# A change to a kernel

A Trainium2 kernel in raw Bass. Each change is traced through the code before it is run; then its result is given, and at the end why.

## The inputs

From the reference program:

~~~python
D_MODEL = 1024
BATCH = 1
SEQ = 256
DEPTH = 2
PLE_DIM = 256
HEAD_DIM = 128
MIX_WIDTH = D_MODEL
N_HEADS_A = MIX_WIDTH // (2 * HEAD_DIM)
A_QK_DIM = HEAD_DIM // 2
A_V_DIM = HEAD_DIM
N_HEADS_B = MIX_WIDTH // (2 * HEAD_DIM)
N_HEADS_C = MIX_WIDTH // HEAD_DIM
ROPE_THETA = 500000.0
ROPE_FRACTION = 4
QBLK = 128
DILATED_PATTERNS = ((128, 1), (512, 4), (2048, 16))
FORGET_BIAS_INIT = 2.0
RMS_EPS = 1e-6
N_EVEN = (DEPTH + 1) // 2
N_ODD = DEPTH // 2
A_QK_WIDTH = N_HEADS_A * 2 * A_QK_DIM
A_V_WIDTH = N_HEADS_A * A_V_DIM
B_WIDTH = N_HEADS_B * HEAD_DIM
EVEN_IN = 2 * A_QK_WIDTH + A_V_WIDTH + 3 * B_WIDTH + N_HEADS_B + MIX_WIDTH
ODD_IN = 4 * MIX_WIDTH
GRID_W = 64
CTX_LEN = 256
HEAD_DIM_2 = 64
A_HEADS = (D_MODEL // HEAD_DIM_2) // 2
A_KV_HEADS = 2
A_WIDTH = A_HEADS * HEAD_DIM_2
B_HEADS = (D_MODEL // HEAD_DIM_2) // 2
B_WIDTH_2 = B_HEADS * HEAD_DIM_2
DECAY_LORA = 64
ICLR_LORA = 64
GATE_LORA = 128
C_HEADS = D_MODEL // HEAD_DIM_2
C_KV_HEADS = 4
def setup_inputs(seed=0):
    out = dict(first_inputs(seed))
    for name, value in second_inputs(seed + 1).items():
        if name != "x":
            out[name + "_2"] = value
    return out
def setup_inputs(seed=0):
    import zlib
    import numpy as np
    out = dict(_drawn_inputs(seed))
    spreads = {}
    factors = {'norm_g': 4.308,
     'b_forget': 64.0,
     'qn_a': 8.0,
     'kn_a': 8.0,
     'qn_b': 8.0,
     'kn_b': 8.0,
     'lam_q1': 8.0,
     'lam_q2': 2.767,
     'subln_g': 8.0,
     'qn_c': 8.0,
     'kn_c': 8.0,
     'b_mod_2': 11.476,
     'q_gain_2': 64.0,
     'k_gain_2': 64.0,
     'rwkv_w2_2': 5.659,
     'rwkv_a0_2': 3.381,
     'rwkv_a2_2': 2.744,
     'rwkv_k_k_2': 64.0,
     'rwkv_k_a_2': 59.576,
     'rwkv_gn_w_2': 64.0,
     'rwkv_gn_b_2': 64.0,
     'sink_2': 177.449,
     'ctx_2': 5.187,
     'c_ctx_2': 5.608,
     'ffn_in_2': 4.73,
     'ffn_out_2': 4.756,
     'rwkv_r_k_2': 8.0,
     'odd_w_in_2': 8.0,
     'odd_w_out_2': 8.0}
    for name, (base, spread) in spreads.items():
        noise = np.random.default_rng([zlib.crc32(name.encode()), seed]).standard_normal(out[name].shape)
        drawn = base * np.exp(spread * noise) if base else spread * noise
        out[name] = __import__('jax').numpy.asarray(drawn.astype(out[name].dtype))
    for name, factor in factors.items():
        out[name] = (out[name] * factor).astype(out[name].dtype)
    return out
~~~

## The kernel

This version passes the check below. Parts that the changes do not touch are left out, as marked.

~~~python
from contextlib import ExitStack
import numpy as np
import concourse.bass as bass
from concourse import mybir
ALU = mybir.AluOpType
ACT = mybir.ActivationFunctionType
F32 = mybir.dt.float32
F32R = mybir.dt.float32r
I32 = mybir.dt.int32
AX_X = mybir.AxisListType.X
P = 128
D = 1024
KC = D // P
SEQ = 256
CTX = 256
TOK = SEQ + CTX
COLS = 256
TILE = KC * COLS
RING = 3
BANKS = 8
# ... lines 21 to 26 stand in the diff
LAGS_LATE, JOIN_LATE = (0, 2, 4), 5
LAGS_ENTRY, SUM_AT, SECOND_AT = (0, 0, 4), 4, 2
PAIR_LAG = 2
AHEAD = 3
D_FF = 2816
FFC = D_FF // P
# ... lines 33 to 138 left out
    at, out = 0, {}
# ... lines 140 to 144 left out
    for layer in range(2):
# ... lines 146 to 176 left out
        self.slot, self.taken = 0, 0
# ... lines 178 to 184 left out
MIXERS = ({"name": "w_in_even", "out": "w_out_even", "v": (4, 5, 10, 11), "z": (12, 13, 14, 15),
# ... lines 186 to 188 left out
def mixer_halves(layer):
    mixer = MIXERS[layer]
    halves = [("v", tile, m, j) for j, tile in enumerate(mixer["v"]) for m in range(2)]
    for q_tile, k_tile, q, k in mixer["heads"]:
        halves += [("heads", q_tile, m, q + m) for m in range(2)] + [("heads", k_tile, m, k + m) for m in range(2)]
    return halves + [("z", tile, m, 2 * j + m) for j, tile in enumerate(mixer["z"]) for m in range(2)]
# ... lines 195 to 238 left out
    for at, item in enumerate(main + [("none", 0)]):
# ... lines 240 to 259 left out
        self.flat, self.tok, self.gain, self.dim, self.scale, self.rope = flat, tok, gain, dim, scale, rope
def weight_order():
    order = []
# ... lines 263 to 272 left out
        for kind, tile, m, _ in mixer_halves(layer):
# ... lines 274 to 296 left out
    return kind in ("split", "mixed") and tok == TOK
# ... lines 298 to 303 left out
class Half:
    def __init__(self, kind, tile, m, k0, nk, c):
        self.kind, self.tile, self.m, self.k0, self.nk, self.c = kind, tile, m, k0, nk, c
def ffn_halves(order, n):
    halves = []
    for at, (name, which, j) in enumerate(order):
# ... lines 310 to 316 left out
def blend_halves(order, layer):
    halves = []
    for name, j in BLENDS[layer]:
        at = order.index((name, 0, j))
        if name == "w_in_a" and j == 2:
            halves.append(Half("k", at, 0, 0, KC, 0))
        elif name == "w_in_a":
            halves += [Half("q", at, m, 0, KC, 2 * j + m) for m in range(2)]
        elif name == "w_in_r":
            halves += [Half("shift", at, m, 0, KC, 2 * j + m) for m in range(2) if 2 * j + m < 15]
# ... lines 327 to 332 stand in the diff
class Turns:
    def __init__(self):
        self.n = 0
    def next(self):
        self.n += 1
        return (self.n - 1) % BANKS, (self.n - 1) // BANKS
class Tally:
    def __init__(self):
        self.seen = {}
    def __call__(self, name, more):
        before = self.seen.get(name, 0)
        self.seen[name] = before + more
        return before
def build(nc, ins, out):
    order = weight_order()
    with ExitStack() as ctx:
        def sb(name, shape, dt=F32, stack=ctx):
            return stack.enter_context(nc.sbuf_tensor(name, shape, dt))
        sems = {}
        def sem(name):
            if name not in sems:
                sems[name] = ctx.enter_context(nc.semaphore(name))
            return sems[name]
        psum = [ctx.enter_context(nc.psum_tensor(f"bank{b}", [P, 512], F32)) for b in range(BANKS)]
        bank_full = [sem(f"bank_full{b}") for b in range(BANKS)]
        bank_free = [sem(f"bank_free{b}") for b in range(BANKS)]
        slot_loaded = [sem(f"slot_loaded{r}") for r in range(RING)]
        x = sb("x", [P, KC, TOK])
        with ExitStack() as own:
            hn = sb("hn", [P, KC, TOK], F32, own)
        w_hi = sb("w_hi", [P, SPLITS, KC, P], F32R)
        w_lo = sb("w_lo", [P, SPLITS, KC, P], F32R)
# ... lines 365 to 382 left out
        def const(name):
# ... lines 384 to 389 left out
        def phase(name, shapes, stack=None):
            if stack is not None:
                return {n: sb(f"{name}_{n}", s, dt, stack) for n, (s, dt) in shapes.items()}
            with ExitStack() as own:
                return phase(name, shapes, own)
        f = lambda *s: ([P, *s], F32)
# ... lines 396 to 406 stand in the diff
            common = phase("mix", {"const": f(two_n), "small": f(s2_n), "o": f(KC, TOK)}, stack)
            ph3 = phase("rec", {"r": f(4, TOK), "k": f(4, TOK), "v": f(4, TOK), "lora": f(3, TOK), "temps": f(8, TOK),
                                "own": f(4, 2 * TOK), "more": f(8, TOK), "bt1": f(4, TOK),
                                "vt": f(4, 512), "total": f(2, 2, 4, 4)})
            ph2 = phase("mix_in", {"before": f(15, TOK), "x_hi": parts_of_x, "x_lo": parts_of_x, "w_hi": parts_of_w, "w_lo": parts_of_w,
                                   "q": f(4, TOK), "k": f(1, TOK), "v": f(4, P), "pT": f(2, 512)})
# ... lines 413 to 423 left out
        ph5 = phase("ffn", {n: ([P, k, TOK], F32R) for n, k in (("x_hi", KC), ("x_lo", KC), ("h_hi", FFC), ("h_lo", FFC))})
        chunks_of = phase("ffn_in", {"below": f(2 * KC + FFC, TOK), "scaled": f(KC, TOK)})
        ffn_gate, ffn_hidden = sq2, rs2
        squares_of = [sq2[:, 0, :], sq2[:, 1, :], rs2[:, 0, :], rs2[:, 1, :]]
        squares = [squares_of[0]] + [squares_of[1 + (c - 1) % 3] for c in range(1, KC)]
# ... lines 429 to 434 stand in the diff
                return [ph5["h_hi"][:, k:k + 2, :].rearrange("p c (k m) -> p (c k) m", m=P) for k in (at, at + 2)]
            return w_hi[:, n % SPLITS], w_lo[:, n % SPLITS]
        def last_half(n):
# ... lines 438 to 464 left out
        def mixer_steps(layer):
# ... lines 466 to 468 left out
            for g, (_, _, q, k) in enumerate(MIXERS[layer]["heads"]):
                names, dim, rope = ("c", 128, "c") if layer else (("a", 64, "a") if g < 2 else ("b", 128, None))
# ... lines 471 to 651 left out
        def decays(hf):
            sums = [[("sums", d, hf, n) for n in range(5 + d)] for d in range(2)]
            products = [[("decay", d, hf, n) for n in range(6)] for d in range(2)]
# ... lines 655 to 664 left out
        def recurrence_order():
            sums, products = decays(0)
# ... lines 667 to 732 left out
        def _(pe):
# ... lines 734 to 741 left out
            def take_bank():
                b, use = turns.next()
                if use:
                    pe.wait_ge(bank_free[b], use)
                return psum[b], bank_full[b]
            done_tiles, last_product = [0], [0]
            def take_tile():
                n = tile_no[0]
                tile_no[0] += 1
                if done_tiles[0]:
                    b, use = last_product[0] % BANKS, last_product[0] // BANKS
                    pe.wait_ge(bank_full[b], use + 1)
                    pe.nop().then_inc(sem("tile_used"), done_tiles[0])
                    done_tiles[0] = 0
                pe.wait_ge(slot_loaded[n % RING], 16 * (n // RING + 1))
                return ring[n % RING]
            def release_tile(product=None):
                done_tiles[0] += 1
                last_product[0] = turns.n - 1 if product is None else product
            def first(mm):
                if done_tiles[0]:
                    mm.then_inc(sem("tile_used"), done_tiles[0])
                    done_tiles[0] = 0
# ... lines 765 to 814 left out
                pe.wait_ge(sem("normed"), tally.seen.get("normed", 0) - KC * (1 + later) + kc + 1)
# ... lines 816 to 823 left out
                    pe.wait_ge(sem("w_split"), b_w + c + 1)
# ... lines 825 to 841 left out
                            mm.then_inc(sem("w_used"), 1)
# ... lines 843 to 850 left out
                pe.wait_ge(sem("w_split"), out_base[0] + c + 1)
# ... lines 852 to 865 left out
                    mm.then_inc(sem("w_used"), 1)
                return pe.matmul(bank[:, 0:tok], low[:, kc, :], hi, start=False, stop=kc == KC - 1)
            out_base = []
            def project_parts(tok):
# ... lines 870 to 884 left out
                    pe.wait_ge(sem("w_split"), out_base[0] + c + 1)
# ... lines 886 to 888 left out
                def products(c, t, kc, begins):
                    high, low = mixed_half(0)(c)
# ... lines 891 to 897 left out
                        mm.then_inc(sem("w_used"), 1)
# ... lines 899 to 917 left out
            def rates(w, hf, ms):
                taken = [take_bank() for d in range(2)]
# ... lines 920 to 927 left out
            def blend(layer):
# ... lines 929 to 937 left out
                def k_and_values():
                    (bank, full), (v_bank, v_full) = take_bank(), take_bank()
                    keep_busy(bank, WARM_PARTED)
                    pe.wait_ge(sem("w_split"), b_w + 1)
# ... lines 942 to 946 left out
                    def chunk(n, to, half, cols, kc):
                        high, low = mixed_half(layer)(n)
# ... lines 949 to 955 left out
                            mm.then_inc(sem("w_used"), 1)
# ... lines 957 to 973 left out
                                    pe.wait_ge(sem("w_split"), b_w + 2)
# ... lines 975 to 977 left out
                def dense(n):
                    h = halves[n]
                    pe.wait_ge(sem("w_split"), b_w + n + 1)
# ... lines 981 to 985 left out
                    high, low = mixed_half(layer)(n)
# ... lines 987 to 994 left out
                            mm.then_inc(sem("w_used"), 1)
                        mm = pe.matmul(bank[:, :], low[:, kc, :], hi, start=False, stop=kc == KC - 1)
                    mm.then_inc(full, 1)
                def values():
                    w = take_tile()
                    taken = [take_bank() for _ in range(2)]
# ... lines 1001 to 1044 left out
            def head_norms(steps):
                b_sq = tally("qk_squares", sum(st.gain is not None for st in steps))
                b_n = tally("qk_normed", sum(st.rope is not None and st.gain is not None for st in steps))
# ... lines 1048 to 1095 left out
            def attention_pairs(us):
# ... lines 1097 to 1099 left out
                def step(i):
                    if i < n:
                        two = us[2 * i:2 * i + 2]
                        taken = [take_bank() for _ in two]
# ... lines 1104 to 1111 left out
                    if i >= lag + 1:
# ... lines 1113 to 1115 left out
                        for b, use in copied[j]:
                            pe.wait_ge(bank_free[b], use + 1)
# ... lines 1118 to 1126 left out
                    if lag <= i < n + lag:
# ... lines 1128 to 1130 left out
                        for e in range(2):
                            u = us[2 * j + e]
                            bank, full = take_bank()
                            copied[j].append(((turns.n - 1) % BANKS, (turns.n - 1) // BANKS))
                            for kt in range(u.keys // P):
                                mm = pe.transpose(bank[:, kt * P:(kt + 1) * P],
# ... lines 1137 to 1168 stand in the diff
                    wf = s1("w_f").rearrange("p (k c) -> p k c", c=4)
                    for kc in range(KC):
                        mm = pe.matmul(bank[0:4, 0:SEQ], wf[:, kc, :], hn[:, kc, 0:SEQ], start=kc == 0, stop=kc == KC - 1)
                    mm.then_inc(full, 1)
                for what, i in mixer_order(layer):
# ... lines 1174 to 1179 left out
                    elif what == "unit":
# ... lines 1181 to 1185 left out
                        if i == 3:
                            b, use = taken["v"]
                            pe.wait_ge(bank_free[b], use + 1)
                        scores(i)
            def leave(layer):
# ... lines 1191 to 1193 left out
                for c in range(KC):
                    bank, full = take_bank()
                    for kc in range(2):
                        mm = pe.matmul(bank[:, 0:SEQ], ple[:, kc, c * P:(c + 1) * P], pin[:, kc, :],
                                       start=kc == 0, stop=kc == 1)
                        if kc == 0:
# ... lines 1200 to 1239 stand in the diff
                    sum_squares(c, token_parts(SEQ, layer))
            def ffn(layer, which, tok):
                halves = halves_of[2 * layer + which]
                b_h, b_w = tally("hidden", FFC), tally("w_split", len(halves))
# ... lines 1244 to 1250 left out
                taken = [take_bank() for _ in range(2)]
                def enter(n):
                    if n == 2:
                        taken.append(take_bank())
                    pe.wait_ge(sem("w_split"), b_w + n + 1)
# ... lines 1256 to 1258 left out
                def chunk(n, t, cols, kc):
# ... lines 1260 to 1269 left out
                    if n and ends:
                        mm.then_inc(sem("w_used"), 1)
# ... lines 1272 to 1289 left out
                for n, h in enumerate(halves):
                    if n < begun or (ends and h.kind == "out" and h.c >= KC - 2):
                        continue
                    pe.wait_ge(sem("w_split"), b_w + n + 1)
# ... lines 1294 to 1326 left out
                            mm.then_inc(sem("w_used"), 1)
# ... lines 1328 to 1335 left out
                    pe.wait_ge(sem("w_split"), b_w + n + 1)
# ... lines 1337 to 1339 left out
                def products(n, t, kc, used):
# ... lines 1341 to 1348 left out
                        mm.then_inc(sem("w_used"), 1)
# ... lines 1350 to 1372 left out
            def recurrence():
# ... lines 1374 to 1400 left out
                def small(product, h, c):
# ... lines 1402 to 1415 left out
                def step(what, i, *more):
# ... lines 1417 to 1457 left out
                    if what == "products":
# ... lines 1459 to 1474 left out
                        taken = [take_bank() for d in range(2)]
# ... lines 1476 to 1506 left out
                    taken = [take_bank() for d in range(2)]
# ... lines 1508 to 1592 left out
        def _(act):
# ... lines 1594 to 1607 left out
                act.dma_start(ph1["pos_i"][:], ins["positions"]).then_inc(sem("one_in"), 16)
                act.dma_start(ph1["const"][:], ins["one"]).then_inc(sem("one_in"), 16)
                act.dma_start(ph1["small"][:], ins["small_one"]).then_inc(sem("one_in"), 16)
# ... lines 1611 to 1632 left out
                nc.scalar.activation(ph2["x_hi"][:, kc, 0:tok], ph2["o"][:, kc, 0:tok], ACT.Copy).then_inc(sem("o_hi_ready"), 1)
# ... lines 1634 to 1816 left out
            added = [0]
            def split_high(halves, n, used, place=split_half, private=EARLY, slots=SPLITS):
                h = halves[n]
                act.wait_ge(slot_loaded[h.tile % RING], 16 * (h.tile // RING + 1))
                if n >= slots + private:
                    act.wait_ge(sem("w_used"), used + n - slots + 1)
                nc.scalar.activation(place(n)[0][:, 0:h.nk, :], raw_half(h), ACT.Copy).then_inc(sem("w_hi_ready"), 1)
# ... lines 1824 to 1827 left out
                    act.wait_ge(sem("w_used"), used + n - LAST_SPLITS + 1)
                nc.scalar.activation(last_half(n)[0][:, 0:h.nk // 2], raw_last(h), ACT.Copy).then_inc(sem("w_hi_ready"), 1)
            def norm_stage(kind, which, tok, summed):
# ... lines 1831 to 1852 left out
                if kind in ("split", "mixed"):
# ... lines 1854 to 1856 left out
                    x_hi = (ph5 if kind == "split" else mixed[layer])["x_hi"]
# ... lines 1858 to 1875 left out
            def head_norms(steps, ready=None):
                def step(what, i):
# ... lines 1878 to 1881 left out
                    if what == "square":
                        if ready is not None:
                            b, use = ready(i)
                            act.wait_ge(bank_free[b], use + 1)
# ... lines 1886 to 1891 left out
            def attention(us):
# ... lines 1893 to 1895 left out
                def step(i):
                    if i < n:
                        b, use = turns.next()
                    if 2 <= i < n + 2:
                        u = us[i - 2]
                        bank, free = full_bank()
                        nc.scalar.activation(u.bufs["pT"][:, (i - 2) % 2, 0:u.width], bank[:, 0:u.width], ACT.Copy).then_inc(sem("pT_ready"), 1)
                        act.wait_ge(sem("pT_ready"), b_t + i - 1)
                        act.nop().then_inc(free, 1)
                    if i < n:
# ... lines 1906 to 1912 left out
                        last.then_inc(bank_free[b], 1)
                        act.wait_ge(bank_free[b], use + 1)
                        act.nop().then_inc(sem("exp_ready"), 1)
                    if i >= 3:
# ... lines 1917 to 1921 left out
                        nc.scalar.activation(u.dst, bank[p0:p0 + dv, 0:k * P].rearrange("p (k t) -> p k t", k=k),
                                             ACT.Copy).then_inc(free, 1)
                return step, came_out
            def attention_pairs(us):
# ... lines 1926 to 1928 left out
                def step(i):
                    taken = [turns.next() for _ in range(2)] if i < n else []
                    if i >= lag + 1:
# ... lines 1932 to 1937 left out
                        nc.scalar.activation(dst, src, ACT.Copy).then_inc(done, 1)
                    if lag <= i < n + lag:
                        for e in range(2):
                            u = us[2 * (i - lag) + e]
                            bank, free = full_bank()
                            nc.scalar.activation(u.bufs["pT"][:, e, 0:u.keys], bank[:, 0:u.keys], ACT.Copy).then_inc(free, 1)
                    for e, (b, _) in enumerate(taken):
# ... lines 1945 to 1947 left out
                        for k in range(u.parts):
                            last = nc.scalar.activation(u.bufs["p"][:, (2 * i + e) % slots, k * w:(k + 1) * w],
                                                        psum[b][:, k * w:(k + 1) * w], ACT.Exp, bias=stats[:, at, k:k + 1],
# ... lines 1951 to 1956 stand in the diff
                scores, came_out = attention(units)
                def source(i):
                    if i < 8:
# ... lines 1960 to 1967 stand in the diff
                        nc.scalar.activation(ph1["v"][:, m, c * COLS:(c + 1) * COLS], bank[:, 0:COLS], ACT.Copy).then_inc(free, 1)
                    elif kind == "heads":
                        nc.scalar.activation(ph1["q"][:, c, :], bank[:, 0:SEQ], ACT.Copy).then_inc(free, 1)
                    elif h <= SILU_AFTER[layer]:
                        nc.scalar.activation(ph1["z"][:, c, :], bank[:, 0:SEQ], ACT.Copy).then_inc(free, 1)
                        raw.append(h)
# ... lines 1974 to 1981 left out
                def forget():
# ... lines 1983 to 1988 left out
                    nc.scalar.activation(ph1["cum"][0:4, 1, :], ph1["cum"][0:4, 1, :], ACT.Ln, bias=1.0).then_inc(sem("forget_ln"), 1)
                def silu():
                    other_table()
                    b, use = evicted[raw[-1]]
                    act.wait_ge(bank_free[b], use + 1)
# ... lines 1994 to 1996 left out
                for what, i in mixer_order(layer):
# ... lines 1998 to 2005 left out
                    elif what == "silu":
                        silu()
                    elif what != "products":
# ... lines 2009 to 2019 stand in the diff
                    if c >= 4:
                        act.wait_ge(sem("square_added"), added[0] + c - 3)
                    if layer:
                        act.wait_ge(sem("ctx_in"), 16)
                        nc.scalar.activation(squares[c][:, SEQ:TOK], x[:, c, SEQ:TOK], ACT.Square)
                    nc.scalar.activation(squares[c][:, 0:SEQ], hn[:, c, 0:SEQ],
                                         ACT.Square).then_inc(sem("squares"), 2 if layer and c == KC - 1 else 1)
                    if c == KC - 1:
                        added[0] += ADDED
# ... lines 2029 to 2034 stand in the diff
                    nc.scalar.activation(ph1["gate"][:, c % 2, :], bank[:, 0:SEQ], ACT.Sigmoid).then_inc(free, 1)
                    if c == KC - 1:
# ... lines 2037 to 2040 left out
            def ffn(layer, which, tok):
                halves = halves_of[2 * layer + which]
                b_g, b_p, b_u = tally("gate_ready", FFC), tally("product_ready", FFC), tally("w_used", len(halves) - 1)
                other_table()
                act.wait_ge(sem("normed"), tally.seen["normed"])
# ... lines 2046 to 2050 left out
                for n, h in enumerate(halves):
# ... lines 2052 to 2059 left out
                    if h.kind == "gate":
                        bank, free = full_bank()
                        nc.scalar.activation(ffn_gate[:, h.c % 2, 0:tok], bank[:, 0:tok], ACT.Silu).then_inc(sem("gate_ready"), 1)
                        act.wait_ge(sem("gate_ready"), b_g + h.c + 1)
                        act.nop().then_inc(free, 1)
                    elif h.kind == "up":
                        turns.next()
                        act.wait_ge(sem("product_ready"), b_p + h.c + 1)
                        nc.scalar.activation(ph5["h_hi"][:, h.c, 0:tok], ffn_hidden[:, h.c % 2, 0:tok],
                                             ACT.Copy).then_inc(sem("hidden_hi"), 1)
# ... lines 2070 to 2082 left out
                if (layer, which) in ((0, 0), (0, 1)):
                    act.wait_ge(sem("w_used"), b_u + len(halves) - 2)
# ... lines 2085 to 2093 left out
            def fetch_two():
                act.dma_start(ph2["const"][:], ins["two"]).then_inc(sem("two_in"), 16)
                act.dma_start(ph2["small"][:], ins["small_two"]).then_inc(sem("two_in"), 16)
            def fetch_window():
                act.dma_start(ph4["const"][:], ins["win"]).then_inc(sem("window_in"), 16)
            def recurrence():
# ... lines 2100 to 2123 left out
                def step(d, what, i, *more):
# ... lines 2125 to 2147 left out
                    elif what == "inner":
                        lvl, one = more
# ... lines 2150 to 2200 left out
                act.wait_ge(sem("normed"), tally.seen.get("normed", 0))
# ... lines 2202 to 2211 left out
        def _(dve):
# ... lines 2213 to 2303 left out
            def split_low(halves, n, place=split_half):
                h = halves[n]
                if n == 0:
                    split_base[0] = tally("w_hi_ready", len(halves))
                dve.wait_ge(sem("w_hi_ready"), split_base[0] + n + 1)
                high, low = place(n)
                V.tensor_tensor(low[:, 0:h.nk, :], raw_half(h), high[:, 0:h.nk, :].bitcast(F32),
                                ALU.subtract).then_inc(sem("w_split"), 1)
# ... lines 2312 to 2318 left out
                                ALU.subtract).then_inc(sem("w_split"), 1)
# ... lines 2320 to 2334 left out
                                               ALU.mult, ALU.mult).then_inc(sem("normed"), 1)
# ... lines 2336 to 2343 left out
                    V.tensor_tensor(to["x_lo"][:, kc, cols], scaled[:, kc, cols], to["x_hi"][:, kc, cols].bitcast(F32),
                                    ALU.subtract).then_inc(sem("normed"), 1)
# ... lines 2346 to 2390 left out
                V.tensor_tensor(ph2["x_lo"][:, kc, 0:tok], ph2["o"][:, kc, 0:tok], ph2["x_hi"][:, kc, 0:tok].bitcast(F32),
                                ALU.subtract).then_inc(sem("o_split"), 1)
# ... lines 2393 to 2496 left out
            def gated_part(c, t):
# ... lines 2498 to 2502 left out
                added = V.scalar_tensor_tensor(x[:, c, cols], src, modv[:, layer, v, c, t:t + 1], x[:, c, cols], ALU.mult, ALU.add)
# ... lines 2504 to 2588 left out
            def attention_pairs(us):
# ... lines 2590 to 2602 left out
                def rescaled(i):
                    u, at = us[2 * i], 2 * i % 4
                    for b, use in read[i]:
                        dve.wait_ge(bank_free[b], use + 1)
# ... lines 2607 to 2613 left out
                def step(i):
# ... lines 2615 to 2618 left out
                    if i >= lag + 1:
                        u = us[2 * (i - lag - 1)]
                        if u.bufs is ph4:
# ... lines 2622 to 2624 left out
                            V.tensor_tensor(u.dst[1], src, u.dst[0].bitcast(F32), ALU.subtract).then_inc(free, 1)
# ... lines 2626 to 2631 left out
            def mixer(layer):
                halves, units = mixer_halves(layer), mixer_units(layer)
                norms = head_norms(mixer_steps(layer))
# ... lines 2635 to 2642 stand in the diff
                    if kind != "heads":
                        if m == 0:
                            beside[0] = side.take()
                        if beside[0] is not None:
                            modulate(beside[0], [2 * m, 2 * m + 1], ph1["products"])
# ... lines 2648 to 2654 left out
                    link(V.tensor_copy(ph1["pos"][:], ph1["pos_i"][:]))
                    for k, name in enumerate(("freq_a", "freq_c")):
                        cos, sin = ph1["rope"][:, 2 * k, :], ph1["rope"][:, 2 * k + 1, :]
                        link(V.tensor_scalar(sin, ph1["pos"][:], c1(name), None, ALU.mult))
                        link(V.tensor_scalar(ph1["turn"][:], sin, 1.0 / two_pi, magic, ALU.mult, ALU.add))
                        link(V.tensor_scalar(ph1["turn"][:], ph1["turn"][:], -magic, None, ALU.add))
                        for part in (hi, mid, lo):
                            link(V.scalar_tensor_tensor(sin, ph1["turn"][:], -part, sin, ALU.mult, ALU.add))
# ... lines 2663 to 2666 left out
                def forget():
                    turns.next()
                    dve.wait_ge(sem("forget_ln"), 1)
                    cum = ph1["cum"]
# ... lines 2671 to 2694 left out
                for g in range(KC // 2):
                    if 25 + 2 * g <= SILU_AFTER[layer]:
                        dve.wait_ge(sem("z_ready"), b_z + 2 * g + 2)
                    else:
# ... lines 2699 to 2701 left out
                        dve.wait_ge(bank_free[b], use + 1)
                    b, use = came_out[last_unit[g]]
                    dve.wait_ge(bank_free[b], use + 1)
                    o, z = (ph1[name][:, 2 * g:2 * g + 2, :] for name in ("o", "z"))
                    V.tensor_tensor(o, o, z, ALU.mult).then_inc(sem("gated"), 1)
            def leave(layer):
                b_u, b_x = tally("gate_used", KC), tally("x_embedded", KC)
                beside = [None]
                def products(c):
                    if c % 2 == 0:
# ... lines 2712 to 2727 stand in the diff
                    dve.wait_ge(sem("gate_used"), b_u + c + 1)
                    V.tensor_tensor(hn[:, c, 0:SEQ], hn[:, c, 0:SEQ], x[:, c, 0:SEQ], ALU.add).then_inc(sem("x_embedded"), 1)
                    products(c)
                dve.wait_ge(sem("x_embedded"), b_x + KC)
                for c in range(0, KC, 4):
                    link(V.tensor_copy(x[:, c:c + 4, 0:SEQ], hn[:, c:c + 4, 0:SEQ]))
            def ffn(layer, which, tok):
# ... lines 2735 to 2737 left out
                b_g, b_p, b_h = tally("gate_ready", FFC), tally("product_ready", FFC), tally("hidden_hi", FFC)
                def hidden_low(c):
                    dve.wait_ge(sem("hidden_hi"), b_h + c + 1)
                    V.tensor_tensor(ph5["h_lo"][:, c, 0:tok], ffn_hidden[:, c % 2, 0:tok],
                                    ph5["h_hi"][:, c, 0:tok].bitcast(F32), ALU.subtract).then_inc(sem("hidden"), 1)
                for n, h in enumerate(halves):
# ... lines 2744 to 2762 left out
                    elif h.kind == "up":
                        bank, free = full_bank()
                        dve.wait_ge(sem("gate_ready"), b_g + h.c + 1)
# ... lines 2766 to 2788 left out
            def recurrence():
# ... lines 2790 to 2823 left out
                def update(i, kind, d, lvl):
                    inverse = kind == "inverse"
                    parity = d if inverse else 1 - d
                    part = blocks(scan[d]["m"] if inverse else scan[d]["mt"][i % 2], lvl, parity)
                    bank, free = full_bank()
                    link(V.tensor_tensor(part, part, blocks(bank[:, :], lvl, parity), ALU.subtract))
                    dve.nop().then_inc(free, 1)
                    dve.nop().then_inc(sem(f"m_ready{d}" if inverse else f"mt_ready{d}"), 1)
                def step(d, what, i, *more):
# ... lines 2833 to 2864 left out
                    elif what == "inner":
                        lvl, one = more
# ... lines 2867 to 2935 left out
def _by_head(order, width=64):
    return np.concatenate([np.arange(h * width, (h + 1) * width) for h in order])
def _lay_out(i):
# ... lines 2939 to 2951 left out
    order = weight_order()
# ... lines 2953 to 3012 left out
~~~

## The check

Each version is built for the chip and then run in the instruction-level simulator with its race detector on. The run must end, and the outputs must be finite and agree with the reference within bounds. A version can fail by a data race, a semaphore race, a deadlock, NaN or inf, wrong values, a read of memory that it has not written, or a refusal by the build. The simulator fills memory that was never written with NaN and refuses most reads of bytes that still belong to an earlier tile. The race detector takes semaphore waits and drains, with what follows from them, as order. Queue order serves between TensorE's matmuls and transposes, except in the row-tile case below; on another engine it does not order a compute instruction's write after an earlier compute instruction's read, whatever the distance. It also counts as data races, when nothing orders them, two engines on one PSUM bank and 32-partition quadrant, reads included; two matmuls from different row tiles of one tiling mode into one bank and quadrant; and two Pool instructions in which different Q7 cores both read or both write the same 16 partitions, the cores being counted from each operand's start partition. A wait on an engine's compute instruction covers its earlier compute instructions. Most reads of SBUF or PSUM bytes last written under another tensor's name are refused, padding included.

## Change 1, to the kernel above

~~~diff
--- before.py
+++ after.py
@@ -21,6 +21,7 @@
 SPLITS = 2
 LAST_SPLITS = 5
 EARLY = 3
+FIRST_SPLITS, FIRST_AHEAD = 3, 2
 OUT_FIRST = 4
 OUT_BEGUN = 2
 WARM, WARM_PARTED = 9, 5
@@ -327,6 +328,13 @@
         elif j < 5:
             halves += [Half("q", at, m, 0, KC, 2 * j + m) for m in range(2)]
     return halves
+VALUES = 8
+def first_halves(order, layer):
+    name, out = MIXERS[layer]["name"], MIXERS[layer]["out"]
+    halves = [Half(kind, order.index((name, 0, tile)), m, 0, KC, c) for kind, tile, m, c in mixer_halves(layer)[VALUES:]]
+    for kind, at in (("out", order.index((out, 0, 0))), ("gate", order.index(("w_gate", layer, 0)))):
+        halves += [Half(kind, at + c // 2, c % 2, 0, KC, c) for c in range(KC)]
+    return halves
 def out_halves(order, name):
     at = order.index((name, 0, 0))
     return [Half("out", at + c // 2, c % 2, 0, KC, c) for c in range(KC)]
@@ -396,11 +404,16 @@
         parts_of_x, parts_of_w = ([P, KC, TOK], F32R), ([P, SPLITS, KC, P], F32R)
         one_at, one_n = columns({n: CONST_WIDTH[n] for n in CONST_GROUPS["one"]})
         s1_at, s1_n = columns(SMALL_ONE)
-        ph1 = phase("one", {
-            "const": f(one_n), "small": f(s1_n), "pos_i": ([P, SEQ], I32), "pos": f(SEQ),
-            "rope": f(4, SEQ), "turn": f(SEQ),
-            "q": f(16, SEQ), "v": f(2, D), "z": f(KC, SEQ), "o": f(KC, SEQ), "cum": f(3, SEQ),
-            "s": f(2, 512), "p": f(3, 512), "pT": f(2, 512), "gate": f(2, SEQ), "products": f(2, TOK)})
+        first_x, first_w = ([P, KC, SEQ], F32R), ([P, FIRST_SPLITS, KC, P], F32R)
+        with ExitStack() as stack:
+            ph1 = phase("one", {
+                "x_hi": first_x, "x_lo": first_x, "w_hi": first_w, "w_lo": first_w,
+                "const": f(one_n), "small": f(s1_n), "pos_i": ([P, SEQ], I32), "pos": f(SEQ),
+                "rope": f(4, SEQ), "turn": f(SEQ),
+                "v": f(2, D), "z": f(KC, SEQ), "o": f(KC, SEQ), "cum": f(3, SEQ),
+                "p": f(3, 512), "pT": f(2, 512), "gate": f(2, SEQ), "products": f(2, TOK)}, stack)
+            ph1.update(phase("one", {"q": f(16, SEQ)}))
+            ph1.update(phase("one", {"o_hi": first_x, "o_lo": first_x}))
         two_at, two_n = columns({n: CONST_WIDTH[n] for n in CONST_GROUPS["two"]})
         s2_at, s2_n = columns(SMALL_TWO)
         with ExitStack() as stack:
@@ -429,6 +442,10 @@
         halves_of = [ffn_halves(order, n) for n in range(4)]
         parts_of = [blend_halves(order, layer) for layer in range(2)]
         parts_out, window_halves = out_halves(order, "w_out_2e"), out_halves(order, "w_out_2o")
+        halves_first = [first_halves(order, layer) for layer in range(2)]
+        o_parts = ph1["o_hi"], ph1["o_lo"]
+        def first_half(n):
+            return ph1["w_hi"][:, n % FIRST_SPLITS], ph1["w_lo"][:, n % FIRST_SPLITS]
         def split_half(n):
             if n < EARLY:
                 at = 1 + 4 * n
@@ -1137,32 +1154,53 @@
                                                   u.bufs["p"][:, (2 * j + e) % slots, kt * P:(kt + 1) * P], ident)
                             mm.then_inc(full, 1)
                 return step
+            first_base = [0]
+            def split_products(layer, n, x_hi, x_lo, wait_part):
+                h = halves_first[layer][n]
+                pe.wait_ge(sem("w_split"), first_base[0] + n + 1)
+                tile_no[0] = h.tile + 1
+                if h.m == 1:
+                    release_tile()
+                bank, full = take_bank()
+                high, low = first_half(n)
+                for kc in range(KC):
+                    if wait_part:
+                        wait_part(kc)
+                    mm = pe.matmul(bank[:, 0:SEQ], high[:, kc, :], x_hi[:, kc, :], start=kc == 0, stop=False)
+                    if kc == 0:
+                        first(mm)
+                    mm = pe.matmul(bank[:, 0:SEQ], high[:, kc, :], x_lo[:, kc, :], start=False, stop=False)
+                    if kc == 0 and n > 0:
+                        mm.then_inc(sem("w_used"), 1)
+                    mm = pe.matmul(bank[:, 0:SEQ], low[:, kc, :], x_hi[:, kc, :], start=False, stop=kc == KC - 1)
+                mm.then_inc(full, 1)
             def mixer(layer):
                 halves, units = mixer_halves(layer), mixer_units(layer)
                 norms, scores = head_norms(mixer_steps(layer)), attention(units)
                 done = {name: tally(name, n) for name, n in (("heads_roped", (4, 8)[layer]), ("heads_plain", (6, 0)[layer]))}
                 taken = {}
+                first_base[0] = tally("w_split", len(halves_first[layer]))
                 def dense(h):
                     kind, tile, m, c = halves[h]
+                    if h >= VALUES:
+                        split_products(layer, h - VALUES, ph1["x_hi"], ph1["x_lo"], h == VALUES and wait_split)
+                        return
                     if m == 0:
                         taken["tile"] = take_tile()
                     w = taken["tile"]
                     bank, full = take_bank()
-                    if kind == "v":
-                        taken["v"] = (turns.n - 1) % BANKS, (turns.n - 1) // BANKS
+                    taken["v"] = (turns.n - 1) % BANKS, (turns.n - 1) // BANKS
                     for kc in range(KC):
                         wait_normed(kc)
-                        if kind == "v":
-                            mm = pe.matmul(bank[:, 0:COLS], hn[:, kc, m * P:(m + 1) * P],
-                                           w[:, kc * COLS:(kc + 1) * COLS], start=kc == 0, stop=kc == KC - 1)
-                        else:
-                            mm = pe.matmul(bank[:, 0:SEQ], w[:, kc * COLS + m * P:kc * COLS + (m + 1) * P],
-                                           hn[:, kc, 0:SEQ], start=kc == 0, stop=kc == KC - 1)
+                        mm = pe.matmul(bank[:, 0:COLS], hn[:, kc, m * P:(m + 1) * P],
+                                       w[:, kc * COLS:(kc + 1) * COLS], start=kc == 0, stop=kc == KC - 1)
                         if kc == 0:
                             first(mm)
                     mm.then_inc(full, 1)
                     if m == 1:
                         release_tile()
+                def wait_split(kc):
+                    pe.wait_ge(sem("hn_split"), KC * layer + kc + 1)
                 def forget():
                     bank, full = take_bank()
                     pe.wait_ge(sem("one_in"), 48)
@@ -1200,40 +1238,15 @@
                             first(mm)
                     mm.then_inc(full, 1)
                 release_tile()
-                b_g = tally("gated", KC // 2)
-                added = []
+                def wait_output(kc):
+                    pe.wait_ge(sem("outputs_split"), KC // 2 * layer + kc // 2 + 1)
+                def wait_sum(kc):
+                    pe.wait_ge(sem("sums_split"), KC * layer + kc + 1)
+                at = len(halves_first[layer]) - 2 * KC
                 for c in range(KC):
-                    if c % 2 == 0:
-                        w = take_tile()
-                    added.append((turns.n % BANKS, turns.n // BANKS))
-                    bank, full = take_bank()
-                    m = c % 2
-                    for kc in range(KC):
-                        if c == 0:
-                            pe.wait_ge(sem("gated"), b_g + kc // 2 + 1)
-                        mm = pe.matmul(bank[:, 0:SEQ], w[:, kc * COLS + m * P:kc * COLS + (m + 1) * P],
-                                       ph1["o"][:, kc, :], start=kc == 0, stop=kc == KC - 1)
-                        if kc == 0:
-                            first(mm)
-                    mm.then_inc(full, 1)
-                    if m:
-                        release_tile()
+                    split_products(layer, at + c, *o_parts, c == 0 and wait_output)
                 for c in range(KC):
-                    if c % 2 == 0:
-                        w = take_tile()
-                    bank, full = take_bank()
-                    m = c % 2
-                    for kc in range(KC):
-                        if c == 0:
-                            b, use = added[kc]
-                            pe.wait_ge(bank_free[b], use + 1)
-                        mm = pe.matmul(bank[:, 0:SEQ], w[:, kc * COLS + m * P:kc * COLS + (m + 1) * P],
-                                       x[:, kc, 0:SEQ], start=kc == 0, stop=kc == KC - 1)
-                        if kc == 0:
-                            first(mm)
-                    mm.then_inc(full, 1)
-                    if m:
-                        release_tile()
+                    split_products(layer, at + KC + c, ph1["x_hi"], ph1["x_lo"], c == 0 and wait_sum)
                     if c == 2:
                         sum_squares(0, token_parts(SEQ, layer))
                 for c in range(ADDED, KC):
@@ -1951,6 +1964,9 @@
                                                         accum_out=stats[:, at, 2 + k:3 + k])
                         last.then_inc(bank_free[b], 1)
                 return step
+            first_used = [0]
+            def first_weight(layer, n):
+                split_high(halves_first[layer], n, first_used[0], first_half, 0, FIRST_SPLITS)
             def mixer(layer):
                 halves, units = mixer_halves(layer), mixer_units(layer)
                 evicted, raw = {}, []
@@ -1960,8 +1976,15 @@
                         return evicted[9 + 2 * i]
                     return came_out[3 if i == 8 else 7]
                 norms = head_norms(mixer_steps(layer), source)
+                first_used[0] = tally("w_used", len(halves_first[layer]) - 1)
+                b_n = tally.seen["normed"] - KC
+                for kc in range(KC):
+                    act.wait_ge(sem("normed"), b_n + kc + 1)
+                    nc.scalar.activation(ph1["x_hi"][:, kc, :], hn[:, kc, 0:SEQ], ACT.Copy).then_inc(sem("hn_hi_ready"), 1)
                 def dense(h):
                     kind, tile, m, c = halves[h]
+                    if h + FIRST_AHEAD >= VALUES:
+                        first_weight(layer, h + FIRST_AHEAD - VALUES)
                     bank, free = full_bank()
                     evicted[h] = (turns.n - 1) % BANKS, (turns.n - 1) // BANKS
                     if kind == "v":
@@ -2009,11 +2032,25 @@
                         norms(what, i)
             def leave(layer):
                 b_u, b_x = tally("gate_used", KC), tally("x_embedded", KC)
+                at = len(halves_first[layer]) - 2 * KC
+                for g in range(KC // 2):
+                    act.wait_ge(sem("gated"), KC // 2 * layer + g + 1)
+                    nc.scalar.activation(o_parts[0][:, 2 * g:2 * g + 2, :], ph1["o"][:, 2 * g:2 * g + 2, :],
+                                         ACT.Copy).then_inc(sem("outputs_hi"), 1)
                 for c in range(KC):
                     bank, free = full_bank()
                     nc.scalar.activation(hn[:, c, 0:SEQ], bank[:, 0:SEQ], ACT.Copy).then_inc(free, 1)
+                def sum_high(c):
+                    b, use = came[c]
+                    act.wait_ge(bank_free[b], use + 1)
+                    nc.scalar.activation(ph1["x_hi"][:, c, :], x[:, c, 0:SEQ], ACT.Copy).then_inc(sem("sums_hi"), 1)
+                came = []
                 for c in range(KC):
-                    turns.next()
+                    first_weight(layer, at + c + 2)
+                    if c:
+                        sum_high(c - 1)
+                    came.append(turns.next())
+                sum_high(KC - 1)
                 other_table()
                 def embedded(c):
                     act.wait_ge(sem("x_embedded"), b_x + c + 1)
@@ -2029,6 +2066,8 @@
                 for c in range(KC):
                     if c == 3:
                         take_sums(token_parts(SEQ, layer))
+                    if c + 2 < KC:
+                        first_weight(layer, at + KC + c + 2)
                     bank, free = full_bank()
                     if c >= 2:
                         act.wait_ge(sem("gate_used"), b_u + c - 1)
@@ -2635,8 +2674,14 @@
                 scores, came_out = attention(units)
                 evicted, beside = {}, [None]
                 b_z = tally("z_ready", SILU_AFTER[layer] - 23)
+                for kc in range(KC):
+                    dve.wait_ge(sem("hn_hi_ready"), KC * layer + kc + 1)
+                    V.tensor_tensor(ph1["x_lo"][:, kc, :], hn[:, kc, 0:SEQ], ph1["x_hi"][:, kc, :].bitcast(F32),
+                                    ALU.subtract).then_inc(sem("hn_split"), 1)
                 def dense(h):
                     kind, tile, m, c = halves[h]
+                    if h + FIRST_AHEAD >= VALUES:
+                        split_low(halves_first[layer], h + FIRST_AHEAD - VALUES, first_half)
                     evicted[h] = turns.next()
                 def products(h):
                     kind, _, m, _ = halves[h]
@@ -2712,16 +2757,31 @@
                         beside[0] = side.take()
                     if beside[0] is not None:
                         modulate(beside[0], [2 * (c % 2), 2 * (c % 2) + 1], ph1["products"])
+                at = len(halves_first[layer]) - 2 * KC
+                for g in range(KC // 2):
+                    dve.wait_ge(sem("outputs_hi"), KC // 2 * layer + g + 1)
+                    V.tensor_tensor(o_parts[1][:, 2 * g:2 * g + 2, :], ph1["o"][:, 2 * g:2 * g + 2, :],
+                                    o_parts[0][:, 2 * g:2 * g + 2, :].bitcast(F32), ALU.subtract).then_inc(sem("outputs_split"), 1)
+                def sum_low(c):
+                    dve.wait_ge(sem("sums_hi"), KC * layer + c + 1)
+                    V.tensor_tensor(ph1["x_lo"][:, c, :], x[:, c, 0:SEQ], ph1["x_hi"][:, c, :].bitcast(F32),
+                                    ALU.subtract).then_inc(sem("sums_split"), 1)
                 held = [turns.next() for c in range(KC)]
                 for c in range(KC):
+                    split_low(halves_first[layer], at + c + 2, first_half)
                     bank, free = full_bank()
                     V.tensor_tensor(x[:, c, 0:SEQ], bank[:, 0:SEQ], x[:, c, 0:SEQ], ALU.add).then_inc(free, 1)
+                    if c:
+                        sum_low(c - 1)
                     products(c)
+                sum_low(KC - 1)
                 for c in range(KC):
                     if c == 3:
                         take_sums(token_parts(SEQ, layer))
                     if 1 <= c - 2:
                         add_square(c - 2, TOK if layer else SEQ, KC + layer)
+                    if c + 2 < KC:
+                        split_low(halves_first[layer], at + KC + c + 2, first_half)
                     for b, use in (held[c], turns.next()):
                         dve.wait_ge(bank_free[b], use + 1)
                     V.tensor_tensor(hn[:, c, 0:SEQ], hn[:, c, 0:SEQ], ph1["gate"][:, c % 2, :], ALU.mult).then_inc(sem("gate_used"), 1)
~~~

### Trace

1. The diff, hunk by hunk.
   - Constants: `FIRST_SPLITS, FIRST_AHEAD = 3, 2`.
   - `first_halves`: per layer, the non-value mixer halves, then 8 out halves and 8 gate halves.
   - `ph1`: adds `x_hi`, `x_lo`, `w_hi`, `w_lo`, drops `s`, and overlays `o_hi`/`o_lo` on the bytes of `q`.
   - `first_half(n)`: slot n % 3.
   - PE: `split_products`; `dense` uses it for h >= 8; `leave` uses it for out and gate.
   - ACT: `first_weight`, the `hn` high split, `outputs_hi`, `sum_high`.
   - DVE: `split_low` calls, `hn_split`, `outputs_split`, `sum_low`.

2. Counts. The value tiles give 4 * 2 = 8 halves, heads 16 (`q` has 16 chunks, all of them filled), z 8: 32 in all. `halves_first` is 24 + 16 = 40 and `at` = 24. `dense` calls n = h - 6 for h = 6..31, so n = 0..25. The first leave loop calls `at + c + 2` = 26..33, and the gate loop, for c = 0..5, calls 34..39. Each n comes once, in order, on ACT and DVE alike. `w_used` rises for n > 0, so 39 times, matching `tally("w_used", len(halves_first[layer]) - 1)`. `w_hi_ready` and `w_split` both rise by 40.

3. Can a weight slot be overwritten early? `if n >= slots + private` is n >= 3, and the wait is `used + n - 2`. Half m increments `w_used` on its second matmul, so n - 2 increments mean half n - 2 has started and half n - 3 on the same slot is finished, because matmuls complete in program order, as the Trainium skill's TensorE page states. n = 3 waits for 1, n = 20 for 18, n = 39 for 37. DVE writes the low part only after `w_hi_ready`, so it inherits the order. In layer 1, n = 0..2 carry no `w_used` wait, but ACT has evicted gate 7 of layer 0, whose `bank_full` follows half 39. Closed.

4. Can a raw tile be refilled while ACT or DVE reads it? `tile_used` for it comes from `first(mm)` in the half with `h.m == 1`, after `pe.wait_ge(sem("w_split"), first_base[0] + n + 1)`. That wait covers both engines' reads of both halves. A value or PLE tile still pending is released by the next product's `first(mm)`.

5. Does the ring of three stall? Call the value tiles t0..t3. n = 0 at h = 6 needs t4, hence t1 released; that is signalled when PE takes the tile for h = 4. n = 2 at h = 8 needs t2, signalled at h = 6. n = 4 needs t3, signalled by the first matmul of h = 8; n = 6 at h = 12 needs t4, released as h = 9 begins. If the PLE tile sits between z and out, as PE's order of use implies, out tile 0 at h = 30 needs the z tile released at h = 29, and n = 28 needs the PLE tile, released in out 0. No stall follows.

6. Does ACT's early wait make a cycle in the mixer? At `dense(h)` ACT waits for PE to have begun half n - 2 = h - 8, which is product h itself. PE needs only `w_split` through h - 8, sent at `dense(h - 2)`. ACT already waited for the whole of product h at `full_bank()`. DVE newly blocks at `dense(h)`, so a bank freed only by a later DVE item could matter; the body of `mixer_order` and the norm steps are left out. The printed ACT eviction steps free each bank within a few items, against a rotation of eight. This remains a small risk.

7. Leave, out products. PE c = 0 waits `outputs_split` 1..4 by kc // 2. ACT waits `gated` at 4 * layer + g + 1, then DVE waits `outputs_hi`. ACT then evicts the eight PLE banks, so banks are free. At c = 0 ACT runs `first_weight` 26, waiting for half 24 to begin, and half 24 was split at h = 30. At c = 3 it splits 29 after half 27 begins, then `sum_high(2)` waits `bank_free` of out 2. DVE at c = 3 splits 29, adds out 3, and does `sum_low(2)`. At c = 7 ACT splits 33 once out 7 has begun. Out 7 needs 31, done at c = 5. The tail calls handle chunk 7, so `sums_split` reaches 8 per layer. No cycle.

8. Gate loop with `sum_squares(0)` between gates 2 and 3: does `first_weight` for gate 5, which needs gate 3 begun, starve the squares? It stands immediately before `full_bank()` for gate 3 in the c = 3 trip, a stronger old wait, so no ACT work is newly held back. DVE at c = 3 runs `add_square(1)` before splitting gate 5; the squares need at most gate 3, whose split was issued at DVE c = 1. At c = 5, `add_square(3)` precedes the split of gate 7, while gates 5 and 6 are already split. Closed.

9. Is the overlay of `q` safe? `q` is 16 * 256 * 4 = 16384 bytes; `o_hi` and `o_lo` are 8192 each. `gated` for g = 0 can precede the last unit, but ACT enters `leave` only after evicting every unit in its mixer, and those waits follow PE's reads of `q`. DVE writes `o_lo` after ACT. In layer 1, ACT refills `q` after `sum_high` waited on every out bank, so PE has finished with the parts. All 16 chunks are rewritten under the name `q` before use.

10. Who writes `x_hi` and `x_lo` before reading? `hn_hi_ready` follows `normed`; DVE subtracts and signals `hn_split`; PE waits for all eight chunks at h = 8, and later halves follow that wait. In `leave`, ACT overwrites after evicting the z halves. `x` is added by DVE, read by ACT after `bank_free`, then read by DVE after `sums_hi`, so the same-engine read after write has a semaphore path. The final copy into `x` follows `sum_low`, hence ACT's read. `hn` is overwritten by ACT only after `gated`, which follows DVE's `hn_split` work.

11. Space and legality. `ph1` now holds about 106 KiB plus constants: parts 40, `q` 16, the rest 50. `ph5` alone holds 32 + 88 = 120 KiB in overlaid space; the constants' widths are left out, so the sum is not closed. Products pair F32R with F32R, and values stay F32 with F32. Each output is [128, 256] fp32, 1 KiB of a bank. PE does not touch SBUF for output. No printed line uses the removed `s`; scores are exponentiated straight from PSUM.

12. Does moving constants off `ph1`'s base endanger the DMA? The `positions`, `one` and `small_one` loads stand at ACT's start, while `fetch_two` and `fetch_window` fetch later phases. Nothing printed reloads `ph1` over `ph5`.

13. Removed waits. PE's `gated` and `bank_free` waits go with the direct reads of `o` and `x`; `outputs_split` and `sums_split` replace them. `taken["v"]` still names the last value bank.

14. Weighing: no certain fault was found. The riskiest new access is the write of `o_hi` over `q`, closed by ACT's evictions of all units before `leave`. The residue is DVE's blocking inside the unprinted item order and the unseen constant widths. The forecast is a pass.

Verdict before the run: it passes the check (chance of passing: 80 in 100).

### Result

The version passed the check. It also gave the right result on a Trainium2 chip.

## Why change 1 passed

A near version deadlocked:

~~~text
DeadlockException: Deadlock detected!
simulate(): machine quiescent with 25 timeline(s) still parked — deadlock:
  core 0 I-18235: parked on SemWait { wait: SyncWait { sync_type: semaphore, id: 140, ant_name: Some("w_used"), wait_mode: sem_ge_imm, wait_value: Some(24), wait_reg: None }, receive_overhead_ns: 8 }
  core 0 I-1840: parked on SemWait { wait: SyncWait { sync_type: semaphore, id: 113, ant_name: Some("bank_free5"), wait_mode: sem_ge_imm, wait_value: Some(11), wait_reg: None }, receive_overhead_ns: 12 }
[cut]
~~~

From that version to this one:

~~~diff
--- before.py
+++ after.py
@@ -2034,5 +2034,4 @@
                 b_u, b_x = tally("gate_used", KC), tally("x_embedded", KC)
                 at = len(halves_first[layer]) - 2 * KC
-                first_weight(layer, at + 2)
                 for g in range(KC // 2):
                     act.wait_ge(sem("gated"), KC // 2 * layer + g + 1)
@@ -2048,6 +2047,6 @@
                 came = []
                 for c in range(KC):
+                    first_weight(layer, at + c + 2)
                     if c:
-                        first_weight(layer, at + c + 2)
                         sum_high(c - 1)
                     came.append(turns.next())
@@ -2760,5 +2759,4 @@
                         modulate(beside[0], [2 * (c % 2), 2 * (c % 2) + 1], ph1["products"])
                 at = len(halves_first[layer]) - 2 * KC
-                split_low(halves_first[layer], at + 2, first_half)
                 for g in range(KC // 2):
                     dve.wait_ge(sem("outputs_hi"), KC // 2 * layer + g + 1)
@@ -2771,6 +2769,5 @@
                 held = [turns.next() for c in range(KC)]
                 for c in range(KC):
-                    if c:
-                        split_low(halves_first[layer], at + c + 2, first_half)
+                    split_low(halves_first[layer], at + c + 2, first_half)
                     bank, free = full_bank()
                     V.tensor_tensor(x[:, c, 0:SEQ], bank[:, 0:SEQ], x[:, c, 0:SEQ], ALU.add).then_inc(free, 1)
~~~

The place where the near version broke is the start of `leave`, where half 26's weights are split into one of three slots. `act.wait_ge(sem("w_used"), used + n - slots + 1)` gives 26 - 3 + 1 = 24. Half 0 gives no increment, so the 24th comes from half 24, the first output product. That half needs a bank and, through `wait_output`, `outputs_split`, which follows ACT's `outputs_hi`.

In the passing version `first_weight(layer, at + c + 2)` stands after ACT has issued `outputs_hi` and evicted the eight embedding banks. Half 24's own weights were split at h = 30, so it can begin.

The near version put `first_weight(layer, at + 2)` ahead of both. Its message shows I-18235 parked on `w_used` at 24, which fits layer 0 with a base of 0. I-1840, parked on `bank_free5` at 11, is likely TensorE in `take_bank`, waiting for a bank that ACT would evict later; the message names no engine. DVE's early `split_low` would hold `outputs_split` behind the same half even on its own (not run).

The rule comes from the code: an engine must not wait for a product to begin before it has issued what that product needs.

The trace in hindsight. The forecast was right. Step 7 decided it: it put `outputs_hi` and the embedding evictions before `first_weight` 26 and noted that half 24 was already split. The recount agrees: 40 halves, waits of n - 2, and 32 + 88 = 120 KiB for `ph5`.

Step 14 ranked the `o_hi` overlay as riskiest, while the near version broke at the place step 7 had closed. The pass settles the doubts left open in step 6 (DVE blocking inside the unprinted item order) and step 11 (the space sum), as far as this build and these runs go. Step 5's place for the embedding tile is inferred from PE's order, and steps 6, 11 and 12 rest partly on left-out lines.

To carry over. When weight splits are prefetched through a small slot ring, compute which product each slot wait needs to have begun, and check that the waiting engine has already issued every operand part and bank release that product depends on.
